# A change to a kernel

A Trainium2 kernel in raw Bass. Each change is traced through the code before it is run; then its result is given, and at the end why.

## The inputs

From the reference program:

~~~python
D_MODEL = 1024
BATCH = 1
SEQ = 256
DEPTH = 2
A_HEADS = 8
A_HEAD_DIM = 64
A_ROT_DIM = A_HEAD_DIM // 4
A_WIDTH = A_HEADS * A_HEAD_DIM
MOBA_BLOCK = 256
MOBA_TOPK = 3
MOBA_Q_CHUNK = 16
B_HEADS = 8
B_NOPE_DIM = 64
B_ROPE_DIM = 32
B_QK_DIM = B_NOPE_DIM + B_ROPE_DIM
B_V_DIM = 64
B_WIDTH = B_HEADS * B_V_DIM
B_Q_RANK = 384
B_KV_RANK = 256
ATTN_Q_BLOCK = 128
ROPE_THETA = 500000.0
N_BRANCH = 2
EPS = 1e-6
NEG = -1e30
D_FF = 2816
N_EXPERTS = 8
EXPERT_TOPK = 2
N_DENSE = (DEPTH + 1) // 2
N_MOE = DEPTH // 2
IN_SPLITS = (A_WIDTH, A_WIDTH, A_WIDTH, B_Q_RANK, B_KV_RANK, B_ROPE_DIM, N_BRANCH * D_MODEL)
IN_WIDTH = sum(IN_SPLITS)
SPLIT_IDX = tuple(int(v) for v in np.cumsum(IN_SPLITS)[:-1])
kernel_name = "hybrid_moba_mla_gated_moe_block"
_drawn_inputs = setup_inputs
def setup_inputs(seed: int = 0) -> dict:
    key = jax.random.key(seed)
    ks = jax.random.split(key, 24)
    f32 = jnp.float32
    def w(k, shape, fan_in):
        return jax.random.normal(k, shape, f32) * (fan_in ** -0.5)
    def g(k, shape):
        return 1.0 + 0.1 * jax.random.normal(k, shape, f32)
    return {
        "x": jax.random.normal(ks[0], (BATCH, SEQ, D_MODEL), f32),
        "attn_norm": g(ks[1], (DEPTH, D_MODEL)),
        "w_in": w(ks[2], (DEPTH, D_MODEL, IN_WIDTH), D_MODEL),
        "moba_q_norm": g(ks[3], (DEPTH, A_HEAD_DIM)),
        "moba_k_norm": g(ks[4], (DEPTH, A_HEAD_DIM)),
        "mla_cq_norm": g(ks[5], (DEPTH, B_Q_RANK)),
        "w_uq": w(ks[6], (DEPTH, B_Q_RANK, B_HEADS * B_QK_DIM), B_Q_RANK),
        "mla_ckv_norm": g(ks[7], (DEPTH, B_KV_RANK)),
        "w_ukv": w(ks[8], (DEPTH, B_KV_RANK, B_HEADS * (B_NOPE_DIM + B_V_DIM)), B_KV_RANK),
        "mla_q_norm": g(ks[9], (DEPTH, B_QK_DIM)),
        "mla_k_norm": g(ks[10], (DEPTH, B_QK_DIM)),
        "w_branch_a": w(ks[11], (DEPTH, A_WIDTH, D_MODEL), A_WIDTH),
        "w_branch_b": w(ks[12], (DEPTH, B_WIDTH, D_MODEL), B_WIDTH),
        "w_out": w(ks[13], (DEPTH, D_MODEL, D_MODEL), D_MODEL),
        "ffn_norm": g(ks[14], (DEPTH, D_MODEL)),
        "dense_w_gate_up": w(ks[15], (N_DENSE, D_MODEL, 2 * D_FF), D_MODEL),
        "dense_w_down": w(ks[16], (N_DENSE, D_FF, D_MODEL), D_FF),
        "router_w": w(ks[17], (N_MOE, D_MODEL, N_EXPERTS), D_MODEL),
        "expert_w_gate_up": w(ks[18], (N_MOE, N_EXPERTS, D_MODEL, 2 * D_FF), D_MODEL),
        "expert_w_down": w(ks[19], (N_MOE, N_EXPERTS, D_FF, D_MODEL), D_FF),
    }
def setup_inputs(seed=0):
    import zlib
    import numpy as np
    out = dict(_drawn_inputs(seed))
    spreads = {}
    factors = {}
    for name, (base, spread) in spreads.items():
        noise = np.random.default_rng([zlib.crc32(name.encode()), seed]).standard_normal(out[name].shape)
        drawn = base * np.exp(spread * noise) if base else spread * noise
        out[name] = __import__('jax').numpy.asarray(drawn.astype(out[name].dtype))
    for name, factor in factors.items():
        out[name] = (out[name] * factor).astype(out[name].dtype)
    return out
~~~

## The kernel

This version passes the check below. Parts that the changes do not touch are left out, as marked.

~~~python
import math
from contextlib import ExitStack
import numpy as np
import concourse.bass as bass
from concourse import mybir
F32 = mybir.dt.float32
F32R = mybir.dt.float32r
I32 = mybir.dt.int32
BF16 = mybir.dt.bfloat16
ALU = mybir.AluOpType
ACT = mybir.ActivationFunctionType
AX_X = mybir.AxisListType.X
P = 128
D = 1024
T = 256
NT = T // P
DT = D // P
DEPTH = 2
# ... lines 19 to 31 left out
NEXP, TOPK = 8, 2
CAP = 128
PASSES = -(-T // CAP)
ITEMS = NEXP * PASSES
FF_W = (512, 512, 512, 512, 512, 256)
FF_AT = (0, 512, 1024, 1536, 2048, 2560)
FF = len(FF_W)
BLOCKS = tuple(w // P for w in FF_W)
# ... lines 40 to 48 left out
def pieces(j):
    return {FF - 2: [(0, 2), (2, 3), (3, 4)], FF - 1: [(0, 1), (1, 2)]}.get(j, [(0, 2), (2, 4)])
# ... lines 51 to 68 left out
UNITS = mixer_units(0) + dense_units() + mixer_units(1)
U = {key[:3]: u for u, key in enumerate(UNITS)}
# ... lines 71 to 92 left out
        lo, hi = (BESIDE + tuple(pieces(FF - 2)))[n]
# ... lines 94 to 108 left out
NCONST = _at
# ... lines 110 to 134 left out
        self.bank, self.fill, self.free, self.done = bank, fill, free, done
# ... lines 136 to 138 left out
    def use(self, bank, evacs=1, fills=1):
# ... lines 140 to 146 left out
def trunk(nc, a, out, h_rows):
# ... lines 148 to 163 left out
        for half in range(2):
# ... lines 165 to 200 left out
        for half in range(2):
# ... lines 202 to 206 left out
    tile["route"] = banks.use(0)
    tile["rank"] = banks.use(2)
    tile["total"] = banks.use(3)
    bank_done = list(banks.drains)
# ... lines 211 to 220 left out
    with ExitStack() as ctx:
        def sb(name, shape, dt=F32):
            return ctx.enter_context(nc.sbuf_tensor(name, shape, dt))
        def sem(name):
            return ctx.enter_context(nc.semaphore(name))
# ... lines 226 to 230 left out
        ps = [ctx.enter_context(nc.psum_tensor(f"ps{b}", [P, 512], F32)) for b in range(8)]
# ... lines 232 to 239 left out
        MIX_COLS = 20224
        mix_at, mix = placed("mix", [P, MIX_COLS])
        cst = sb("cst", [P, NCONST])
        gcol = sb("gcol", [P, 2 * (2 * DT + 5)])
# ... lines 244 to 250 left out
        def con(name):
            return cst[:, CONST[name][0]:CONST[name][1]]
        ident = con("ident")
        ms_x, rs_x = small[:, 0:2], small[:, 2:4]
# ... lines 255 to 257 left out
        ss_h = small[:, 20:84].rearrange("p (w c) -> p w c", w=4)
# ... lines 259 to 308 left out
        sel = mix[:, o:o + NT * CAP].rearrange("p (t c) -> p t c", t=NT)
        o = part(6 * (ITEMS + 2))
        route = mix[:, o:o + 6 * (ITEMS + 2)].rearrange("p (q i) -> p q i", q=6)
        o = part(12)
        stage = mix[:, o:o + 6]
        gate_next, gate_now = mix[:, o + 7:o + 8], mix[:, o + 8:o + 9]
        o = part(16 * 5)
        r16 = [mix[:, o + 16 * j:o + 16 * j + 16].rearrange("p (t e) -> p t e", t=NT) for j in range(5)]
# ... lines 317 to 323 stand in the diff
        last_item = over("last_item", [1, 1], ints, I32)
        rows_next, rows_now = (over(n, [CAP, 1], ints + 32 * (j + 1), I32)
                               for j, n in enumerate(("rows_next", "rows_now")))
        o_raw = 3840
        assert ints + 128 <= mix_at + 4 * (o_raw - D)
        g_row = mix[:, o_raw - D:o_raw]
        e_raw = raw + [mix[:, o_raw + UNIT * r:o_raw + UNIT * (r + 1)] for r in range(E_RAW - RAW)]
        assert o_raw + UNIT * (E_RAW - RAW) <= o_tb
        xT = over("xT", [P, DT, T], hT_at, F32)
        eT = [over(f"eT_{n}", [P, DT, CAP], hT_at + 4 * DT * (T + CAP * j)) for j, n in enumerate(("hi", "lo"))]
# ... lines 334 to 339 left out
        drained = [sem(f"bank{b}_drained") for b in range(8)]
        x_in = [sem(f"x{t}_in") for t in range(NT)]
        ident_in = sem("ident_in")
# ... lines 343 to 347 left out
        router_in = sem("router_in")
        half_set = sem("half_set")
        gcol_turned = sem("gcol_turned")
        gcol_set = sem("gcol_set")
# ... lines 352 to 379 left out
        d_y = sem("d_y")
# ... lines 381 to 389 left out
        gath_done = sem("gath_done")
        gath_hi = sem("gath_hi")
        gath_lo = sem("gath_lo")
        g_row_in = sem("g_row_in")
        router_set = sem("router_set")
# ... lines 395 to 402 left out
        rows_added = sem("rows_added")
        route_exp = sem("route_exp")
        sel_bits = sem("sel_bits")
# ... lines 406 to 413 stand in the diff
        dve_step = sem("dve_step")
        def view(b, *shape):
            n = math.prod(shape)
            flat = ps[b][:, 0:n]
            return flat if len(shape) == 1 else flat.rearrange("p (a c) -> p a c", a=shape[0])
# ... lines 419 to 428 left out
        def gain(l, name, j):
            c = DEPTH * G0[name] + l * GN[name] + j
            return gcol[:, c:c + 1]
# ... lines 432 to 436 left out
        def _(sp):
# ... lines 438 to 469 left out
            def load_constants():
                sp.dma_start(cst[:, P:], a["consts"][:, P:]).then_inc(const_in, 16)
                at = 0
                for w, n in (("moba_q_norm", A_DIM), ("moba_k_norm", A_DIM), ("mla_q_norm", B_DIM), ("mla_k_norm", B_DIM)):
                    sp.dma_start(g_heads[:, :, at:at + n], a[w].partition_broadcast(P)).then_inc(heads_in, 16)
                    at += n
# ... lines 476 to 482 stand in the diff
                r = u % RAW
                if u >= RAW:
                    sp.wait_ge(split, u - RAW + 1)
# ... lines 486 to 508 left out
            def raw_free(i, p):
                n = unit_no(i, p)
                if isinstance(n, int) and n < E_RAW:
                    if n < RAW:
                        sp.wait_ge(split, NU - RAW + n + 1)
                    elif n == RAW:
                        sp.wait_ge(merged_ready, DT * DEPTH)
                        sp.dma_start(g_row, a["ffn_norm"][DEPTH - 1].partition_broadcast(P)).then_inc(g_row_in, 16)
# ... lines 517 to 546 left out
        def _(pe):
            def fill(t):
                pe.wait_ge(drained[t.bank], t.free)
# ... lines 550 to 552 left out
            def evacuated(t):
                pe.wait_ge(drained[t.bank], t.done)
            def ready(u):
                pe.wait_ge(split, u + 1)
            def three(out_, left, u, cols, first, final):
# ... lines 558 to 560 left out
                return pe.matmul(out_, l_lo, w_hi[q][:, cols], start=False, stop=final, skip_group_check=True)
            def three_w(out_, u, cols, right, first, final):
                (r_hi, r_lo), q = right, u % SPLIT
                pe.matmul(out_, w_hi[q][:, cols], r_hi, start=first, stop=False, skip_group_check=True)
                pe.matmul(out_, w_hi[q][:, cols], r_lo, start=False, stop=False, skip_group_check=True)
                return pe.matmul(out_, w_lo[q][:, cols], r_hi, start=False, stop=final, skip_group_check=True)
            def own(parts, k, t):
                return [part_[:, k, t * P:(t + 1) * P] for part_ in parts]
# ... lines 569 to 578 stand in the diff
                    start(t_)
                    for m in range(4):
                        last = pe.transpose(ps[t_.bank][:, m * P:(m + 1) * P], x[:, t, (4 * g + m) * P:(4 * g + m + 1) * P], ident)
                    last.then_inc(filled[t_.bank], 1)
            def mixer(l):
# ... lines 584 to 784 left out
                def project_out(t, w, halves):
# ... lines 786 to 788 left out
                    for kk in range(2):
                        kt = 2 * w + kk
                        if t == 0:
                            pe.wait_ge(merged_ready, DT * l + kt + 1)
# ... lines 793 to 815 left out
            def turn_x(t, halves):
                for half in halves:
# ... lines 818 to 820 left out
                    for m in range(4):
                        kt = 4 * half + m
                        last = pe.transpose(ps[t_.bank][:, m * P:(m + 1) * P], x[:, t, kt * P:(kt + 1) * P], ident)
                    last.then_inc(filled[t_.bank], 1)
            def dense():
                def gate_up(j, p, t):
# ... lines 827 to 833 left out
                    for kk in range(4):
                        kt = 4 * (p % 2) + kk
# ... lines 836 to 845 left out
                def down(j, p, t, half, b):
                    lo = pieces(j)[p][0]
                    at = (b - lo) * D + half * 512
                    return three(ps[4 + 2 * t + half][:, :], own(d_hidT[j % 2], b, t), U["dn", j, p], slice(at, at + 512),
                                 j + b == 0, j == FF - 1 and b == BLOCKS[j] - 1)
# ... lines 851 to 861 left out
                for j in range(1, FF):
# ... lines 863 to 874 left out
                    for p, (lo, hi) in enumerate(pieces(j - 1)):
                        ready(U["dn", j - 1, p])
                        for b in range(lo, hi):
                            for t in range(NT):
                                for half in range(2):
                                    last = down(j - 1, p, t, half, b)
                        done_with(last, U["dn", j - 1, p])
                        if p == 0:
# ... lines 883 to 901 stand in the diff
                    evacuated(tile["xT", t, half])
                    for kt in range(4 * half, 4 * half + 4):
                        last = pe.matmul(ps[r_.bank][:, t * NEXP:(t + 1) * NEXP], xT[:, kt, t * P:(t + 1) * P],
                                         router[:, kt, :], start=kt == 0, stop=kt == DT - 1)
                    return last
                pe.wait_ge(router_set, 1)
                start(r_)
# ... lines 909 to 913 left out
                logits(1, 1).then_inc(filled[r_.bank], 1)
                t_ = tile["rank"]
                start(t_)
                chosen, before, every = chosen_b, con("earlier").bitcast(BF16), con("ones").bitcast(BF16)
                bank = ps[t_.bank]
                n_ = tile["total"]
                start(n_)
                total = ps[n_.bank]
# ... lines 922 to 929 left out
                pe.matmul(bank[:, 8:16], before, chosen[:, 1, :], start=False, stop=True, skip_group_check=True).then_inc(filled[t_.bank], 1)
                for t in range(NT):
                    cols = slice(8 * t, 8 * t + 8)
                    pe.matmul(total[:, cols], every, chosen[:, 0, :], start=False, stop=False, skip_group_check=True)
                    last = pe.matmul(total[:, cols], every, chosen[:, 1, :], start=False, stop=True, skip_group_check=True)
                last.then_inc(filled[n_.bank], 1)
# ... lines 936 to 942 left out
            def gate_up_e(i, j, first):
# ... lines 944 to 948 left out
                for piece in range(up_pieces(j)):
# ... lines 950 to 952 left out
                    if first and j == 0 and piece < 2:
                        pe.wait_ge(gath_lo, piece + 1)
# ... lines 955 to 963 left out
                    for kk in range(4):
                        kt = 4 * (piece % 2) + kk
# ... lines 966 to 1004 left out
            def turn_rows(arrived_):
                pe.wait_ge(rows_in, arrived_)
                for g in range(2):
                    for m in range(4):
                        last = pe.transpose(ps[6 + g][:, m * CAP:(m + 1) * CAP], x_rows[:, (4 * g + m) * P:(4 * g + m + 1) * P],
# ... lines 1010 to 1026 stand in the diff
                    pe.wait_ge(gath_lo, i * 2 + 2)
                gate_up_e(i, 0, first)
                if first:
                    places(1)
# ... lines 1031 to 1055 left out
            pe.wait_ge(ident_in, 16)
            pe.wait_ge(first_gain_in, 16)
            pe.transpose(ps[7][:, 0:FIRST_GAINS], gcol_first, ident[0:FIRST_GAINS, 0:FIRST_GAINS]).then_inc(gcol_turned, 1)
# ... lines 1059 to 1062 left out
            n = 2 * GL - FIRST_GAINS
            pe.transpose(ps[6][:, FIRST_GAINS:2 * GL], gcol_rest, ident[0:n, 0:n]).then_inc(gcol_turned, 1)
            mixer(0)
            dense()
# ... lines 1067 to 1075 stand in the diff
            with pe.Fori(1, NEXP) as i:
                item(i)
            with pe.If(last > NEXP - 1):
                with pe.Fori(NEXP, ITEMS) as i:
                    item(i)
            finish_items(last)
        @block.scalar
# ... lines 1083 to 1090 stand in the diff
            act.wait_ge(half_set, 1)
            act.activation(ss_h[:, 0, :], half_neg[:, :], ACT.Square)
            def copy_out(dst, t_, src):
                act.copy(dst, src).then_inc(drained[t_.bank], 1)
            def scaled_out(dst, t_, src, t):
                act.mul(dst, src, rs_x[:, t:t + 1]).then_inc(drained[t_.bank], 1)
# ... lines 1097 to 1101 left out
            def square(n, t):
                if n == 0:
                    act.wait_ge(x_in[t], 16)
                for half in range(2) if n else ():
                    t_ = tile["dense", t, half] if n == 2 else tile["wo", n // 2, t, half]
                    act.wait_ge(drained[t_.bank], t_.done)
                act.activation(h[:, t, :], x[:, t, :], ACT.Square, scale=1.0 / 32, accum_out=ms_x[:, t:t + 1]).then_inc(norm_sq, 1)
            def hT_high(n, t, halves=range(2)):
                for g in halves:
                    t_ = tile["hT", n, t, g]
                    full(t_)
                    for m in range(4):
                        kt = 4 * g + m
                        act.mul(hT_hi[:, kt, t * P:(t + 1) * P], ps[t_.bank][:, m * P:(m + 1) * P],
                                gain(*NORM_GAIN[n], kt)).then_inc(hT_hi_set, 1)
            def low_out(l, t):
                act.wait_ge(norm_rstd, 4 * l + t + 1)
                for name, j, n, at in (("cq", 0, Q_RANK, 0), ("ckv", 1, KV_RANK, Q_RANK)):
# ... lines 1120 to 1122 left out
                    act.activation(mix[:, o_gate + c * Q_RANK:o_gate + c * Q_RANK + n], ps[t_.bank][:, 0:n], ACT.Square,
                                   scale=rs_x[:, t:t + 1], accum_out=ss_low[:, c:c + 1]).then_inc(low_sq, 1)
                    m = n if name == "cq" else LOW - Q_RANK
                    scaled_out(low[:, t, at:at + m], t_, ps[t_.bank][:, 0:m], t)
            def mixer(l):
# ... lines 1128 to 1146 left out
                for j, rs in enumerate(((0, 1), (2,), (3, 4))):
                    t_ = tile["lowT", l, j]
                    full(t_)
                    for n, r in enumerate(rs):
                        g = gain(l, "cq", r) if r < 3 else gain(l, "ckv", r - 3)
                        act.mul(lowT[0][:, r, :], ps[t_.bank][:, n * T:(n + 1) * T], g).then_inc(lowT_hi_set, 1)
# ... lines 1153 to 1195 left out
                for t in range(NT):
                    for half in range(2):
                        t_ = tile["ukv", l, t, half]
                        act.wait_ge(drained[t_.bank], t_.done)
# ... lines 1200 to 1223 left out
                for g in range(8):
                    t_ = tile["gate", l, g]
                    act.wait_ge(drained[t_.bank], t_.done)
# ... lines 1227 to 1243 left out
            def turned_y(l, b):
                for j in range(2):
                    t_ = tile["yT", l, b, j]
                    full(t_)
                    act.copy(yT[0][:, 4 * b + 2 * j:4 * b + 2 * j + 2, :], view(t_.bank, 2, T)).then_inc(yT_hi_set, 1)
            def dense():
                def silu(j, t):
                    act.wait_ge(*unit_use(U["gu", j, 2 if j == FF - 1 else 1]))
# ... lines 1252 to 1255 left out
                    act.activation(d_act[:, t, 0:FF_W[j]], ps[t][:, 0:FF_W[j]], ACT.Silu, scale=rs_x[:, t:t + 1]).then_inc(d_silu, 1)
                def turned_high(j):
                    for t in range(NT):
                        act.wait_ge(d_turn, 2 * j + t + 1)
                        act.copy(d_hidT[j % 2][0][:, 0:BLOCKS[j], t * P:(t + 1) * P],
                                 view((4 if j == 0 else 2) + t, BLOCKS[j], P)).then_inc(d_turned_hi, 1)
# ... lines 1262 to 1275 left out
            def copy_high_e(i, p, first=False):
# ... lines 1277 to 1279 left out
                if isinstance(n, int) and n < SPLIT:
                    act.wait_ge(*unit_use(NU - SPLIT + n))
                else:
# ... lines 1283 to 1291 stand in the diff
            hT_high(0, 1)
            square(0, 0)
            square(0, 1)
# ... lines 1295 to 1317 left out
            copy_high_e(0, 1, True)
            keep_rows(0)
            copy_high_e(0, 2, True)
# ... lines 1321 to 1333 stand in the diff
                    act.wait_ge(hid_done, i * FF + j)
                act.activation(e_act[:, 0:FF_W[j]], ps[0][:, 0:FF_W[j]], ACT.Silu).then_inc(e_silu, 1)
            def silu_last(i):
                act.wait_ge(e_used, i * PER_ITEM - 5)
                act.wait_ge(hid_done, i * FF - 1)
                act.activation(e_act[:, 0:FF_W[-1]], ps[0][:, 0:FF_W[-1]], ACT.Silu).then_inc(e_silu, 1)
            def turned_high_e(no, blocks):
                act.wait_ge(turn_done, no)
                act.copy(e_hidT[0][:, 0:blocks, :], view(2, blocks, CAP)).then_inc(e_turned_hi, 1)
            def results(now, used):
                act.wait_ge(meta_now, now)
                for half in range(2):
                    act.wait_ge(e_used, used[half])
                    act.mul(y_rows[:, half * 512:(half + 1) * 512], ps[4 + half][:, :], gate_now).then_inc(y_out, 1)
            def item(i, first=False):
# ... lines 1349 to 1357 stand in the diff
                    if not (first and p < SPLIT):
# ... lines 1359 to 1365 stand in the diff
                        results(i, [unit_no(i, 5) + 1] * 2)
                    if p in turns:
                        turned_high_e(i * FF + (turns[p] + 1), BLOCKS[turns[p]])
# ... lines 1369 to 1389 left out
        def _(dve):
            steps = [0]
            def step(ins):
                steps[0] += 1
                ins.then_inc(dve_step, 1)
                dve.wait_ge(dve_step, steps[0])
            def full(t_):
                dve.wait_ge(filled[t_.bank], t_.fill)
            def lo(u):
                q, m = u % SPLIT, SIZE[u]
                dve.wait_ge(hi_ready, u + 1)
                dve.tensor_tensor(w_lo[q][:, 0:m], raw[u % RAW][:, 0:m], w_hi[q][:, 0:m].bitcast(F32),
                                  ALU.subtract).then_inc(split, 1)
            def hT_low(n, t, halves=range(2)):
                for g in halves:
                    t_ = tile["hT", n, t, g]
                    dve.wait_ge(hT_hi_set, 16 * n + 8 * t + 4 * g + 4)
                    for m in range(4):
                        kt = 4 * g + m
                        cols = slice(t * P, (t + 1) * P)
                        dve.scalar_tensor_tensor(
                            out=hT_lo[:, kt, cols], in0=ps[t_.bank][:, m * P:(m + 1) * P], scalar=gain(*NORM_GAIN[n], kt),
                            in1=hT_hi[:, kt, cols].bitcast(F32), op0=ALU.mult, op1=ALU.subtract).then_inc(drained[t_.bank], 1)
            def head_pieces(l, w):
# ... lines 1414 to 1439 left out
                def total():
                    step(dve.tensor_tensor(x12, x12, tmp, ALU.add))
                    dve.sem_inc(qk_normed, 1)
                return [scale, gains, cross, straight, total]
            def mixer(l):
# ... lines 1445 to 1455 left out
                for t in range(NT):
                    for j, (lo_, hi) in enumerate(((0, Q_RANK), (Q_RANK, Q_RANK + KV_RANK))):
                        t_ = tile[("cq", "ckv")[j], l, t]
                        dve.wait_ge(drained[t_.bank], t_.done)
                        dve.tensor_scalar(low[:, t, lo_:hi], low[:, t, lo_:hi], rs_low[:, 2 * t + j:2 * t + j + 1], None,
                                          ALU.mult).then_inc(low_scaled, 1)
                def sum_squares(w):
                    dve.wait_ge(sq_ready, 4 * l + w + 1)
                    dim = B_DIM if w >= 2 else A_DIM
                    dve.reduce_sum(ss_h[:, w, :], sq[w % 2][:, 0:NT * HEADS * dim].rearrange("p (h c) -> p h c", c=dim),
                                   AX_X).then_inc(sq_used, 1)
# ... lines 1467 to 1472 left out
                def softmax_max(k):
# ... lines 1474 to 1478 left out
                    ins = dve.scalar_tensor_tensor(out=sc[:, k % 2, :], in0=ps[t_.bank][:, 0:3 * P], scalar=scale,
# ... lines 1480 to 1526 left out
                def take_gates(g):
                    t_ = tile["gate", l, g]
                    full(t_)
                    dve.tensor_tensor(gate[:, 2 * g:2 * g + 2, :], view(t_.bank, 2, T), rs_row.unsqueeze(1).broadcast_to([P, 2, T]),
                                      ALU.mult).then_inc(drained[t_.bank], 1)
                def yT_low(b):
                    for j in range(2):
# ... lines 1534 to 1536 left out
                        dve.tensor_tensor(yT[1][:, ms, :], view(t_.bank, 2, T), yT[0][:, ms, :].bitcast(F32),
                                          ALU.subtract).then_inc(drained[t_.bank], 1)
# ... lines 1539 to 1558 left out
                def merged_low(m):
                    dve.wait_ge(merged_hi_set, DT * l + m + 1)
                    dve.tensor_tensor(merged[1][:, m, :], prod[:, m % 2, 0:T], merged[0][:, m, :].bitcast(F32),
                                      ALU.subtract).then_inc(merged_ready, 1)
                for m in range(DT):
# ... lines 1564 to 1570 left out
                    ins = dve.tensor_tensor(pair, view(t_.bank, 2, T), gates, ALU.mult)
                    ins.then_inc(drained[t_.bank], 1)
                    dve.wait_ge(drained[t_.bank], t_.done)
                    dve.tensor_tensor(pair[:, 0, :], pair[:, 0, :], pair[:, 1, :], ALU.add).then_inc(merged_sum, 1)
# ... lines 1575 to 1579 left out
            def add_to_x(t, *key, halves=range(2)):
                for half in halves:
                    t_ = tile[(*key, t, half)]
                    if key[0] == "dense":
                        dve.wait_ge(d_y, 2 * t + half + 1)
# ... lines 1585 to 1587 left out
                    dve.tensor_tensor(xs, xs, ps[t_.bank][:, :], ALU.add).then_inc(drained[t_.bank], 1)
            def dense():
                def hidden(j, t):
                    dve.wait_ge(d_silu, 2 * j + t + 1)
                    dve.wait_ge(*unit_use(U["gu", j, up_pieces(j) - 1]))
                    w = FF_W[j]
                    ups = ps[t][:, w:2 * w] if j == FF - 1 else ps[2 + t][:, 0:w]
                    dve.scalar_tensor_tensor(out=d_hid[:, t, 0:w], in0=ups, scalar=rs_x[:, t:t + 1],
                                             in1=d_act[:, t, 0:w], op0=ALU.mult, op1=ALU.mult).then_inc(d_hid_done, 1)
                def turned_low(j):
                    for t in range(NT):
                        dve.wait_ge(d_turned_hi, 2 * j + t + 1)
                        cols = slice(t * P, (t + 1) * P)
                        parts = [part_[:, 0:BLOCKS[j], cols] for part_ in d_hidT[j % 2]]
                        dve.tensor_tensor(parts[1], view((4 if j == 0 else 2) + t, BLOCKS[j], P), parts[0].bitcast(F32),
                                          ALU.subtract).then_inc(d_turned, 1)
# ... lines 1604 to 1613 left out
            def turned_x(t):
                t_ = tile["xT", t, 1]
                full(t_)
                dve.tensor_copy(xT[:, 4:8, t * P:(t + 1) * P], view(t_.bank, 4, P)).then_inc(drained[t_.bank], 1)
            def gained(t):
                dve.wait_ge(norm_rstd, 6 + t + 1)
                dve.scalar_tensor_tensor(out=h[:, t, :], in0=x[:, t, :], scalar=rs_x[:, t:t + 1], in1=g_row, op0=ALU.mult,
                                         op1=ALU.mult).then_inc(h_gained, 1)
            def low_of_unit(no, raw_, q, m):
                dve.wait_ge(e_hi_ready, no)
                dve.tensor_tensor(w_lo[q][:, 0:m], e_raw[raw_][:, 0:m], w_hi[q][:, 0:m].bitcast(F32),
                                  ALU.subtract).then_inc(e_split, 1)
            def split_low_e(i, p, first=False):
                low_of_unit(unit_no(i, p) + 1, raw_of(p, first), split_of(p, first), unit_size(p))
            dve.memset(mix[:, o_qka:o_qka + T], 1.0).then_inc(warm_set, 1)
# ... lines 1629 to 1640 stand in the diff
            dve.wait_ge(const_in, 16)
            dve.wait_ge(heads_in, 16 * 4)
            dve.wait_ge(router_in, 16)
            ffn = gcol[:, DEPTH * G0["ffn"] + DT:DEPTH * G0["ffn"] + 2 * DT]
            dve.tensor_tensor(router[:, :, :], router[:, :, :], ffn.unsqueeze(2).broadcast_to([P, DT, NEXP]),
                              ALU.mult).then_inc(router_set, 1)
            mixer(0)
            add_to_x(0, "wo", 0)
            lo(29)
            lo(30)
            hT_low(1, 0)
# ... lines 1652 to 1676 left out
            t_ = tile["route"]
            full(t_)
            lg, less, tmp16, chosen, ex = r16[0], r16[1], r16[2], r16[3], r16[4]
            raw_lg = view(t_.bank, NT, NEXP)
            lower = con("lower8").rearrange("p (e j) -> p e j", e=NEXP).unsqueeze(1).broadcast_to([P, NT, NEXP, NEXP])
            step(dve.tensor_copy(lg, raw_lg))
            other = lg.unsqueeze(2).broadcast_to([P, NT, NEXP, NEXP])
            own = lg.unsqueeze(3).broadcast_to([P, NT, NEXP, NEXP])
            dve.tensor_tensor(r128[0], other, own, ALU.is_gt)
            step(dve.tensor_tensor(r128[1], other, own, ALU.is_equal))
            step(dve.tensor_tensor(r128[1], r128[1], lower, ALU.mult))
            step(dve.tensor_tensor(r128[0], r128[0], r128[1], ALU.add))
# ... lines 1689 to 1719 stand in the diff
                dve.wait_ge(staged, n_staged)
            def places_now(added):
                if added is not None:
# ... lines 1723 to 1731 left out
            def one_hot(column, n_staged):
                stage_item(stage, column, n_staged)
                for t in range(NT):
                    last = dve.tensor_scalar(sel[:, t, :], slot_no, stage[:, t:t + 1], None, ALU.is_equal)
                last.then_inc(sel_ready, 1)
            def gathered(i):
                for g in range(2):
                    dve.wait_ge(gath_hi, i * 2 + (g + 1))
# ... lines 1740 to 1745 stand in the diff
                w = FF_W[j]
                dve.tensor_tensor(e_hid[:, 0:w], e_act[:, 0:w], ps[1][:, 0:w], ALU.mult).then_inc(hid_done, 1)
            def hidden_last(i):
                dve.wait_ge(e_silu, i * FF)
                w = FF_W[-1]
                dve.tensor_tensor(e_hid[:, 0:w], e_act[:, 0:w], ps[0][:, w:2 * w], ALU.mult).then_inc(hid_done, 1)
            def turned_low_e(no, blocks):
                dve.wait_ge(e_turned_hi, no)
                dve.tensor_tensor(e_hidT[1][:, 0:blocks, :], view(2, blocks, CAP), e_hidT[0][:, 0:blocks, :].bitcast(F32),
                                  ALU.subtract).then_inc(e_turned, 1)
            def item(i, first=False):
# ... lines 1757 to 1759 left out
                for p in range(PER_ITEM):
# ... lines 1761 to 1777 left out
                    if p > 9 and p + 1 in [dn_pos(j) for j in range(FF - 1)]:
                        j = [dn_pos(j) for j in range(FF - 1)].index(p + 1)
                        turned_low_e(i * FF + (j + 1), BLOCKS[j])
                    if p == 20:
                        places_now(None if first else i * 16)
                        places_next(i + 2, i + 1)
            def finish_items(i):
                hidden_last(i + 1)
# ... lines 1786 to 1792 stand in the diff
            step(dve.reduce_sum(r2[1], ex, AX_X))
            step(dve.reciprocal(r2[2], r2[1]))
            step(dve.tensor_tensor(ex, ex, r2[2].unsqueeze(2).broadcast_to([P, NT, NEXP]), ALU.mult))
            step(dve.tensor_scalar(r2[4][:, 0:1], r2[3][:, 0:1], float(CAP), float(ITEMS - NEXP), ALU.is_gt, ALU.mult))
            step(dve.tensor_scalar(r2[5][:, 0:1], r2[4][:, 0:1], float(NEXP - 1), None, ALU.add))
            dve.tensor_copy(last_item[0:1, 0:1], r2[5][0:1, 0:1]).then_inc(items_known, 1)
# ... lines 1799 to 1817 left out
        def _(pool):
            pool.memset(half_neg[:, :], -0.5).then_inc(half_set, 1)
            pool.wait_ge(half_set, 1)
            def rstd(dst, src, parts, ms_sem, n, done):
# ... lines 1822 to 1826 left out
                pool.tensor_tensor(dst[:, 0:w], dst[:, 0:w], half_neg[:, 0:w], ALU.pow).then_inc(done, 1)
            def norm_rs(n):
                for t in range(NT):
                    pool.wait_ge(norm_sq, 2 * n + t + 1)
                    pool.tensor_scalar(rs_x[:, t:t + 1], ms_x[:, t:t + 1], 1.0, EPS, ALU.mult, ALU.add).then_inc(norm_ms, 1)
                    pool.wait_ge(norm_ms, 2 * n + t + 1)
                    pool.tensor_tensor(rs_x[:, t:t + 1], rs_x[:, t:t + 1], half_neg[:, 0:1], ALU.pow).then_inc(norm_rstd, 1)
            norm_rs(0)
            for l in range(DEPTH):
# ... lines 1836 to 1838 left out
                for w in range(4):
                    if w == 2:
                        for t in range(NT):
                            t_ = tile["ckv", l, t]
                            pool.wait_ge(drained[t_.bank], t_.done)
# ... lines 1844 to 1857 left out
            def add_rows(y_no):
                pool.wait_ge(y_out, y_no)
                pool.indirect_dma_start(out[0], bass.IndirectOffsetOnAxis(rows_now[:, :], 0), y_rows, None,
                                        compute_op=ALU.add).then_inc(rows_added, 16)
# ... lines 1862 to 1867 left out
            def fetch_item(i):
                pool.wait_ge(gath_done, 2 * i)
# ... lines 1870 to 1896 left out
~~~

## The check

Each version is built for the chip and then run in the instruction-level simulator with its race detector on. The run must end, and the outputs must be finite and agree with the reference within bounds. A version can fail by a data race, a semaphore race, a deadlock, NaN or inf, wrong values, a read of memory that it has not written, or a refusal by the build. The simulator fills memory that was never written with NaN and refuses most reads of bytes that still belong to an earlier tile. The race detector takes semaphore waits and drains, with what follows from them, as order. Queue order serves between TensorE's matmuls and transposes, except in the row-tile case below; on another engine it does not order a compute instruction's write after an earlier compute instruction's read, whatever the distance. It also counts as data races, when nothing orders them, two engines on one PSUM bank and 32-partition quadrant, reads included; two matmuls from different row tiles of one tiling mode into one bank and quadrant; and two Pool instructions in which different Q7 cores both read or both write the same 16 partitions, the cores being counted from each operand's start partition. A wait on an engine's compute instruction covers its earlier compute instructions. Most reads of SBUF or PSUM bytes last written under another tensor's name are refused, padding included.

## Change 1, to the kernel above

~~~diff
--- before.py
+++ after.py
@@ -317,7 +317,6 @@
         o = part(2 * 128)
         r128 = [mix[:, o + 128 * j:o + 128 * j + 128].rearrange("p (t e j) -> p t e j", t=NT, e=NEXP) for j in range(2)]
         first_hot = mix[:, o:o + NT * CAP].rearrange("p (t c) -> p t c", t=NT)
-        first_h = mix[:, 0:D]
         o = part(16)
         r2 = [mix[:, o + 2 * j:o + 2 * j + 2] for j in range(8)]
         ints = -(-(mix_at + 4 * top[0]) // 32) * 32
@@ -406,8 +405,6 @@
         route_ready = sem("route_ready")
         items_known = sem("items_known")
         first_sel = sem("first_sel")
-        first_rows = sem("first_rows")
-        first_staged = sem("first_staged")
         warm_set = sem("warm_set")
         sel_ready = sem("sel_ready")
         staged = sem("staged")
@@ -476,7 +473,7 @@
                 sp.dma_start(router[:, :, :], a["router_w"][0].rearrange("(k p) e -> p k e", p=P)).then_inc(router_in, 16)
             load_x(0)
             for u, (kind, x0, x1, _) in enumerate(UNITS):
-                if u == 1:
+                if u == 2:
                     load_x(1)
                 if u == RAW:
                     load_constants()
@@ -569,10 +566,10 @@
             def done_with(last, u):
                 if used_tile[u] is None:
                     last.then_inc(used, 1)
-            def turn_normed(n, t):
+            def turn_normed(n, t, groups=range(2)):
                 if n == 0:
                     pe.wait_ge(x_in[t], 16)
-                for g in range(2):
+                for g in groups:
                     if n:
                         evacuated(tile["wo", 0, t, g] if n == 1 else tile["dense", t, g])
                     t_ = tile["hT", n, t, g]
@@ -883,19 +880,21 @@
                             turn(j)
                 j = FF - 1
                 pe.wait_ge(d_turned, 2 * FF)
-                for t in range(NT):
+                for half in range(2):
                     for p, (lo, hi) in enumerate(pieces(j)):
-                        if t == 0:
-                            ready(U["dn", j, p])
-                        if t == 1 and p == 1:
-                            turn_normed(2, 0)
+                        ready(U["dn", j, p])
                         for b in range(lo, hi):
-                            for half in range(2):
-                                last = down(j, p, t, half, b)
-                                if b == BLOCKS[j] - 1:
-                                    last.then_inc(d_y, 1)
-                        if t == 1 and p == 0:
-                            done_with(last, U["dn", j, p])
+                            last = down(j, p, 0, half, b)
+                    last.then_inc(d_y, 1)
+                for p, (lo, hi) in enumerate(pieces(j)):
+                    turn_normed(2, 0, (p,))
+                    for b in range(lo, hi):
+                        for half in range(2):
+                            last = down(j, p, 1, half, b)
+                            if b == BLOCKS[j] - 1:
+                                last.then_inc(d_y, 1)
+                    if p == 0:
+                        done_with(last, U["dn", j, p])
             def routing():
                 r_ = tile["route"]
                 def logits(t, half):
@@ -1010,17 +1009,15 @@
                                             ident)
                     last.then_inc(gath_done, 1)
             def gather_first():
+                for b in (6, 7):
+                    pe.wait_ge(drained[b], bank_done[b])
                 pe.wait_ge(first_sel, 1)
-                for half in range(2):
-                    for t in range(NT):
-                        last = pe.matmul(ps[4 + half][:, :], first_hot[:, t, :], x[:, t, half * 512:(half + 1) * 512], start=t == 0,
-                                         stop=t == NT - 1)
-                    last.then_inc(first_rows, 1)
                 for g in range(2):
-                    pe.wait_ge(first_staged, g + 1)
                     for m in range(4):
-                        last = pe.transpose(ps[6 + g][:, m * CAP:(m + 1) * CAP], first_h[:, (4 * g + m) * P:(4 * g + m + 1) * P],
-                                            ident)
+                        cols = slice((4 * g + m) * P, (4 * g + m + 1) * P)
+                        for t in range(NT):
+                            last = pe.matmul(ps[6 + g][:, m * CAP:(m + 1) * CAP], x[:, t, cols], first_hot[:, t, :],
+                                             start=t == 0, stop=t == NT - 1, skip_group_check=True)
                     last.then_inc(gath_done, 1)
             def item(i, first=False):
                 if not first:
@@ -1067,9 +1064,9 @@
             mixer(1)
             pe.wait_ge(const_in, 16)
             routing()
-            for b in range(8):
+            gather_first()
+            for b in range(6):
                 pe.wait_ge(drained[b], bank_done[b])
-            gather_first()
             item(0, True)
             pe.wait_ge(items_known, 1)
             last = pe.value_load(last_item[0:1, 0:1], min_val=NEXP - 1, max_val=ITEMS - 1)
@@ -1083,8 +1080,8 @@
         def _(act):
             def full(t_):
                 act.wait_ge(filled[t_.bank], t_.fill)
+            act.dma_start(cst[:, 0:P], a["consts"][:, 0:P]).then_inc(ident_in, 16)
             act.dma_start(gcol_first, a["attn_norm"].rearrange("l (r c) -> (l r) c", c=P)).then_inc(first_gain_in, 16)
-            act.dma_start(cst[:, 0:P], a["consts"][:, 0:P]).then_inc(ident_in, 16)
             for name, w, n in (("ffn", "ffn_norm", DT), ("cq", "mla_cq_norm", 3), ("ckv", "mla_ckv_norm", 2)):
                 r = DEPTH * G0[name] - FIRST_GAINS
                 act.dma_start(gcol_rest[r:r + DEPTH * n, :], a[w].rearrange("l (r c) -> (l r) c", c=P)).then_inc(gain_in, 16)
@@ -1283,9 +1280,8 @@
                     act.wait_ge(e_used, n + (1 - SPLIT))
                 act.copy(w_hi[q][:, 0:m], e_raw[raw_of(p, first)][:, 0:m]).then_inc(e_hi_ready, 1)
             act.wait_ge(gcol_set, 1)
-            hT_high(0, 0, (0,))
+            hT_high(0, 0)
             hi(0)
-            hT_high(0, 0, (1,))
             hi(1)
             hi(2)
             hi(3)
@@ -1321,13 +1317,20 @@
             turned_x(1)
             square(3, 1)
             act.wait_ge(route_ready, 1)
-            act.activation(r16[4], r16[1], ACT.Exp).then_inc(route_exp, 1)
-            act.activation(ss_h[:, 0, :], r16[1].rearrange("p t e -> p (t e)"), ACT.Silu)
+            act.activation(r16[4], r16[0], ACT.Exp).then_inc(route_exp, 1)
+            act.activation(ss_h[:, 0, :], r16[0].rearrange("p t e -> p (t e)"), ACT.Silu)
             copy_high_e(0, 3, True)
             def gathered(i):
                 for g in range(2):
                     act.wait_ge(gath_done, i * 2 + (g + 1))
                     act.copy(eT[0][:, 4 * g:4 * g + 4, :], view(6 + g, 4, CAP)).then_inc(gath_hi, 1)
+            def gathered_first():
+                for g in range(2):
+                    act.wait_ge(gath_done, g + 1)
+                    for m in range(4):
+                        kt = 4 * g + m
+                        last = act.mul(eT[0][:, kt, :], ps[6 + g][:, m * CAP:(m + 1) * CAP], gain(DEPTH - 1, "ffn", kt))
+                    last.then_inc(gath_hi, 1)
             def silu_e(i, j, first):
                 act.wait_ge(e_used, unit_no(i, up_at(j) + 1) + 1)
                 if not (first and j == 0):
@@ -1349,9 +1352,11 @@
                 order = [p for p in range(PER_ITEM) if not (first and p in (4, 5))]
                 silus = {(7 if first and j == 0 else up_at(j) + 5): j for j in range(FF - 1)}
                 turns = {dn_pos(j) - 1: j for j in range(FF - 1)}
-                if not first:
+                if first:
+                    gathered_first()
+                else:
                     silu_last(i)
-                gathered(i)
+                    gathered(i)
                 for p in order:
                     if p in silus:
                         silu_e(i, silus[p], first)
@@ -1359,7 +1364,7 @@
                         copy_high_e(i, p, first)
                     if p == 3 and not first:
                         turned_high_e(i * FF, BLOCKS[-1])
-                    if p == 8 and first:
+                    if p == 11 and first:
                         keep_rows(1)
                         act.dma_start(out[0].rearrange("(t p) c -> p t c", p=P), x[:, :, :]).then_inc(x_out, 16)
                     if p == 9 and not first:
@@ -1629,12 +1634,11 @@
             dve.wait_ge(gcol_turned, 1)
             dve.tensor_copy(gcol[:, 0:FIRST_GAINS], ps[7][:, 0:FIRST_GAINS]).then_inc(gcol_set, 1)
             dve.wait_ge(gcol_set, 1)
-            hT_low(0, 0, (0,))
+            hT_low(0, 0)
             lo(0)
-            hT_low(0, 0, (1,))
+            lo(1)
             dve.wait_ge(gcol_turned, 2)
             dve.tensor_copy(gcol[:, FIRST_GAINS:], ps[6][:, FIRST_GAINS:2 * GL]).then_inc(gcol_set, 1)
-            lo(1)
             lo(2)
             lo(3)
             hT_low(0, 1)
@@ -1689,31 +1693,27 @@
             step(dve.reduce_sum(tmp16, r128[0], AX_X))
             dve.tensor_scalar(chosen_b, tmp16, TOPK - 0.5, None, ALU.is_lt).then_inc(sel_bits, 1)
             step(dve.tensor_scalar(chosen, tmp16, TOPK - 0.5, None, ALU.is_lt))
+            sign, others = tmp16, less
+            dve.tensor_scalar(sign, chosen, 2.0, -1.0, ALU.mult, ALU.add)
+            step(dve.tensor_scalar(others, chosen, -1.0, 1.0, ALU.mult, ALU.add))
+            r_ = tile["rank"]
+            full(r_)
+            dve.tensor_tensor(sign, sign, view(r_.bank, NT, NEXP), ALU.mult).then_inc(drained[r_.bank], 1)
+            n_ = tile["total"]
+            full(n_)
+            step(dve.tensor_tensor(others, others, view(n_.bank, NT, NEXP), ALU.mult))
+            dve.wait_ge(drained[r_.bank], r_.done)
+            step(dve.tensor_tensor(route[:, 0:2, 1:1 + NEXP], sign, others, ALU.add))
             dve.wait_ge(norm_rstd, 8)
+            for t in range(NT):
+                last = dve.tensor_scalar(first_hot[:, t, :], con("slot_no"), route[:, t, 1:2], rs_x[:, t:t + 1], ALU.is_equal, ALU.mult)
+            last.then_inc(first_sel, 1)
+            dve.reduce_max(r2[3][:, 0:1], ps[n_.bank][:, 0:8], AX_X).then_inc(drained[n_.bank], 1)
             dve.tensor_tensor(lg, raw_lg, rs_x.unsqueeze(2).broadcast_to([P, NT, NEXP]), ALU.mult).then_inc(drained[t_.bank], 1)
             dve.wait_ge(drained[t_.bank], t_.done)
             step(dve.reduce_max(r2[0], lg, AX_X))
-            dve.tensor_tensor(less, lg, r2[0].unsqueeze(2).broadcast_to([P, NT, NEXP]), ALU.subtract).then_inc(route_ready, 1)
-            dve.wait_ge(route_ready, 1)
-            sign, others = tmp16, lg
-            dve.tensor_scalar(sign, chosen, 2.0, -1.0, ALU.mult, ALU.add)
-            step(dve.tensor_scalar(others, chosen, -1.0, 1.0, ALU.mult, ALU.add))
-            t_ = tile["rank"]
-            full(t_)
-            dve.tensor_tensor(sign, sign, view(t_.bank, NT, NEXP), ALU.mult).then_inc(drained[t_.bank], 1)
-            n_ = tile["total"]
-            full(n_)
-            dve.tensor_tensor(others, others, view(n_.bank, NT, NEXP), ALU.mult)
-            step(dve.reduce_max(r2[3][:, 0:1], ps[n_.bank][:, 0:8], AX_X))
-            dve.sem_inc(drained[n_.bank], 1)
-            step(dve.tensor_tensor(route[:, 0:2, 1:1 + NEXP], sign, others, ALU.add))
-            for t in range(NT):
-                last = dve.tensor_scalar(first_hot[:, t, :], con("slot_no"), route[:, t, 1:2], rs_x[:, t:t + 1], ALU.is_equal, ALU.mult)
-            last.then_inc(first_sel, 1)
-            for half in range(2):
-                cols = slice(half * 512, (half + 1) * 512)
-                dve.wait_ge(first_rows, half + 1)
-                dve.tensor_tensor(first_h[:, cols], ps[4 + half][:, :], g_row[:, cols], ALU.mult).then_inc(first_staged, 1)
+            dve.tensor_tensor(lg, lg, r2[0].unsqueeze(2).broadcast_to([P, NT, NEXP]), ALU.subtract).then_inc(route_ready, 1)
+            dve.wait_ge(drained[n_.bank], n_.done)
             slot_no = con("slot_no")
             def stage_item(staged_, column, n_staged):
                 dve.tensor_copy(staged_, route[:, :, bass.ds(column, 1)].rearrange("p q i -> p (q i)")).then_inc(staged, 1)
@@ -1740,6 +1740,15 @@
                     cols = slice(4 * g, 4 * g + 4)
                     dve.tensor_tensor(eT[1][:, cols, :], view(6 + g, 4, CAP), eT[0][:, cols, :].bitcast(F32),
                                       ALU.subtract).then_inc(gath_lo, 1)
+            def gathered_first():
+                for g in range(2):
+                    dve.wait_ge(gath_hi, g + 1)
+                    for m in range(4):
+                        kt = 4 * g + m
+                        last = dve.scalar_tensor_tensor(
+                            out=eT[1][:, kt, :], in0=ps[6 + g][:, m * CAP:(m + 1) * CAP], scalar=gain(DEPTH - 1, "ffn", kt),
+                            in1=eT[0][:, kt, :].bitcast(F32), op0=ALU.mult, op1=ALU.subtract)
+                    last.then_inc(gath_lo, 1)
             def hidden_e(i, j, used):
                 dve.wait_ge(e_silu, i * FF + (j + 1))
                 dve.wait_ge(e_used, used)
@@ -1786,7 +1795,7 @@
                 low_of_unit(i * PER_ITEM + (PER_ITEM - 1), raw_of(0, False), split_of(0, False), unit_size(4))
                 low_of_unit(i * PER_ITEM + PER_ITEM, raw_of(1, False), split_of(1, False), unit_size(5))
                 turned_low_e(i * FF + FF, BLOCKS[-1])
-            gathered(0)
+            gathered_first()
             split_low_e(0, 2, True)
             dve.wait_ge(route_exp, 1)
             step(dve.tensor_tensor(ex, ex, chosen, ALU.mult))
~~~

### Trace

1. Hunks in order.
 - `first_h` (`mix[:, 0:D]`) goes, and so do the semaphores `first_rows` and `first_staged`.
 - SP issues `load_x(1)` at `u == 2` instead of 1.
 - `turn_normed` takes a `groups` argument.
 - The dense tail (j = 5, banks 4..7, `d_y`) runs t = 0 half by half, then t = 1 with one `turn_normed(2, 0, (p,))` per piece.
 - `gather_first` writes banks 6/7 directly from `x` and `first_hot`; the bank waits split into 6,7 before and 0..5 after.
 - ACT swaps two start-up DMAs and merges `hT_high(0, 0)`; Exp/Silu read `r16[0]`; a new `gathered_first` appears; `keep_rows(1)` moves from p 8 to p 11.
 - DVE moves `lo(1)` ahead of the second `gcol` copy, reorders the routing, and gets its own `gathered_first`.

2. Start-up loads. `ident_in` and `first_gain_in` are separate semaphores, and PE waits for both at 16, so the DMA swap changes no order. Could `load_x(1)` at u = 2 block a party SP itself waits for? The printed SP wait is `split, u - RAW + 1`, only for u >= RAW, and `load_x` stands at the head of the trip. At RAW = 2 it would still precede that wait. ACT and DVE reach token tile 1 only after `hi(3)` and `lo(3)`, in both versions. No cycle in the printed lines.

3. Start-up on ACT and DVE. ACT: `hT_high(0,0)` sets `hT_hi_set` to 4, then 8, then `hi(0)`, `hi(1)`. DVE: `hT_low(0,0)` waits 4, then 8; `lo(0)` waits `hi_ready` 1; `lo(1)` waits 2. Every value comes from an earlier ACT line that needs none of those DVE results. `gcol_set` 1 precedes both gain readers.

4. Does anything rely on the second `gcol` copy preceding `split` = 2? The copy increments `gcol_set` to 2 and reads bank 6. The PE lines around the second transpose, and the waits before the next use of bank 6 and of the later gains, are left out. This remains a possible hidden dependence, not a shown fault.

5. Dense tail. FF_W[5] = 256 gives BLOCKS[5] = 2, with pieces (0,1) and (1,2).
 - t = 0: half 0 runs b = 0, 1 into bank 4, `d_y` = 1; half 1 runs b = 0, 1 into bank 5, `d_y` = 2.
 - t = 1: p = 0 turns g = 0, then writes b = 0 to banks 6 and 7, then `done_with`. p = 1 turns g = 1, then b = 1 gives `d_y` = 3 and 4.
 `add_to_x` waits `2 * t + half + 1` = 1, 2, 3, 4, which matches. `start=` is false for j = 5 and `stop` falls at b = 1, so accumulation is unchanged; each half has its own bank.

6. Turns within it. g = 0 waits `evacuated(tile["dense", 0, 0])` and reads x columns 0..511, exactly what that half's add wrote; g = 1 likewise for the second half. Both need `d_y` 1 or 2, already issued. The first turn now precedes `done_with` of dn(5,0). Does DVE reach the t = 0 add only after a split that needs that `used` increment? The DVE order there is left out; the printed lines show no such cycle.

7. Routing, first half. The step after `chosen` covers the reads of `tmp16` by `chosen_b` and `chosen`, so `sign` may overwrite it. `others` is `less`, which no printed line still needs. The step on `others` covers `sign` as well, being a later instruction on the same engine. Bank 2 is read after `full(r_)` and incremented once; `drained[r_.bank]` at `r_.done` plus the step on bank 3's product order the `route` add. PE fills ranks after `sel_bits`, which DVE has given before waiting.

8. `first_hot` lies on the bytes of `r128`, whose last reader is the stepped `reduce_sum`. Its scalars are `route[:, t, 1:2]`, stepped, and `rs_x`, behind `norm_rstd` 8. Both are float32, so they share a dtype, as two pointer scalars must by the Trainium skill's scalar-operand rule.

9. Drain counts. Bank 3 was released by a `sem_inc`; now `reduce_max` carries the one increment, after the stepped product. Its result `r2[3]` is read later, past `dve.wait_ge(drained[n_.bank], n_.done)`. Bank 0: `t_` still names `tile["route"]`, since rank is now `r_`; one increment. The counts agree with the default of one evacuation.

10. Exp's source. `lg` is scaled, waited through `drained`, reduced with a step, then subtracted in place and `route_ready` given. The removed DVE wait on `route_ready` protected `less` and the reuse of `lg` as `others`. Now no printed line writes `lg` after it, so ACT's two reads are undisturbed. Addressing is elementwise for the in-place op.

11. `gather_first`. PE waits banks 6 and 7 to `bank_done`, then `first_sel`. Output is lhsT.T @ rhs: x[:, t, cols] is 128 tokens by 128 features, `first_hot` 128 tokens by 128 slots, giving features by slots, the layout of `eT[:, kt, :]`. Each m uses 128 columns of a 512-column bank. The PSUM rule says `start` clears bits for the whole bank but keeps data. Group m closes with t = 1 before m + 1 starts, so clearing its bits loses nothing. The scaling x·rs_x comes through the hot value; the gain follows at evacuation, matching the old `g_row` product.

12. Evacuation. ACT waits `gath_done` 1, multiplies four slices of bank 6 and gives `gath_hi` 1; DVE then waits 1 and forms lows. Meanwhile PE writes bank 7 and ACT then reads 7: different banks. The last instruction's increment covers the earlier three. `gcol`'s ffn columns are the ones DVE reads for the router; `gain(DEPTH - 1, "ffn", kt)` selects the same offset. `first_sel` comes from DVE after its copy, and `gath_done` follows it, so ACT's reads of these columns come after the copy. `eT` starts at `hT_at` + 8192, past `xT`; all slices are written before reading, and old hT readers on PE precede `gath_done`.

13. Could PE overwrite banks 0..5 early? Item 0 comes after the loop over `range(6)`. DVE's bank 0 and 3 releases depend on no gather result, so these waits end. The removed `first_rows` and `first_staged` waits served only `first_h` and banks 4/5, no longer used for the gather.

14. `keep_rows(1)` at p = 11. The order skips only 4 and 5, so 11 occurs once, ahead of later units. Whether PE must turn item 1's rows before ACT passes p = 10 lies in lines left out.

15. Weighing. No printed line gives a race, a miscount or a bad operand. The riskiest new access is the direct accumulation in banks 6/7 with start clearing, closed by `start=t == 0, stop=t == NT - 1` run group by group after the two bank waits. The residual risk sits in the start-up `gcol` copy, the earlier turn in the dense tail and the p = 11 move. The forecast is a pass.

Verdict before the run: it passes the check (chance of passing: 79 in 100).

### Result

The version failed with a data race.

~~~text
RaceCondition: Single-core race (core 0)
READ(gcol) without proper synchronization with prior op WRITE(gcol) which is DVE instruction #13, but this READ is only synchronized with DVE instructions through #12.
Prior Instruction I-8283 : DVE TensorCopy wait:S[gcol_turned]>=2 out=[dt.float32@gcol_set+16:[[42, 128], [1, 26]]] in=[dt.float32@ps6_set+16:[[512, 128], [1, 26]]]  update:S[gcol_set]++1
Current Instruction I-8301 : DVE TensorTensor wait:S[router_in]>=16 out=[dt.float32@router_set:[[64, 128], [1, 64]]] in=[dt.float32@router_set:[[64, 128], [1, 64]], dt.float32@gcol_set+24:[[42, 128], [1, 8], [0, 8]]] op=AluOpType.mult  update:S[router_set]++1
~~~

## Trying a fix

Step 4 left this hidden dependence open. The message's READ, DVE instruction I-8301, scales `router` with `gcol` and is ordered only through DVE #12; the WRITE, I-8283, is #13, the second `gcol` copy. Moving `lo(1)` ahead made it #12. A repair must wait for `gcol_set` 2 before the read.

~~~diff
--- before.py
+++ after.py
@@ -1646,4 +1646,5 @@
             dve.wait_ge(heads_in, 16 * 4)
             dve.wait_ge(router_in, 16)
+            dve.wait_ge(gcol_set, 2)
             ffn = gcol[:, DEPTH * G0["ffn"] + DT:DEPTH * G0["ffn"] + 2 * DT]
             dve.tensor_tensor(router[:, :, :], router[:, :, :], ffn.unsqueeze(2).broadcast_to([P, DT, NEXP]),
~~~

The two printed `gcol` copies raise `gcol_set` to 1 and then 2, both earlier in the DVE order, so the wait ends and covers the copy. It keeps `lo(1)` where the change put it. The later gain readers likely wait for splits that follow the copy. The remaining risk is a second fault in the routing, the direct gather, the dense tail or the moved `keep_rows(1)`, which this early stop could have hidden; a pass is still more likely. Chance of passing: 77 in 100.

The patched version passed the check.

The run confirms that one wait for the copy's own increment is enough for the check; the patched version was not run on a chip. It is a cure and keeps every move of the change, `lo(1)` included. The sentence before the run that a repair must wait for `gcol_set` 2 was too strict: any order that the check counts from the copy to the multiply would serve, and putting the copy back ahead of `lo(1)` would restore the old one. What Vector gives up is freedom to run the router multiply before that copy is complete. That later gain readers wait for splits after the copy was a guess at left-out lines. The pass shows that the early stop hid no further fault that the check can find.

## Why change 1 failed

The rule that decides is the check's own: a wait on an engine's compute instruction covers its earlier compute instructions, not its later ones. In the kernel before the change the copy stood ahead of `lo(1)`, so whatever Vector learned back from `lo(1)`'s `split` increment covered the copy as well. That route is likely `hT_low(0, 1)`, which waits for ACT's `hT_high(0, 1)` and so for PE's `turn_normed(0, 1)`, issued behind `ready(1)`.

On a chip, likely no harm: the Trainium skill's Vector page measures a same-engine stale read as gone after one intervening Vector op, and `lo(2)`, `lo(3)` and `hT_low(0, 1)` put ten between.

The trace in hindsight. Step 4 put the right question, "Does anything rely on the second `gcol` copy preceding `split` = 2?", but looked to PE and bank 6, took the waits before "the later gains" as left out, and left it as "a possible hidden dependence, not a shown fault". A reader was printed on the same queue: the router multiply with `ffn = gcol[...]`. The Vector lines from the copy to that multiply are all printed, and hold no wait for `gcol_set` 2 and no `step`. The router load is issued in `load_constants()` at `u == RAW`, before SP's first `split` wait, so `router_in` adds no order either.

Step 3's "`gcol_set` 1 precedes both gain readers" covered only the first 16 columns. Step 12 met the router read, "the ones DVE reads for the router", and ordered ACT's reads after the copy through `first_sel` and `gath_done`, without asking what ordered Vector's own read. Step 15 named the `gcol` copy as residual risk yet held that "No printed line gives a race", which is false. The other risks it named, the accumulation in banks 6/7, the earlier turn and the p = 11 move, also stand in the patched version, which passes.

To carry over. When a change moves a write to after an instruction that increments a semaphore, list the later accesses to the written bytes on every engine, the writer's own included, and find what orders each after the write. A wait that reached the write only through that instruction's increment no longer covers it.
